# A change to a kernel

A Trainium2 kernel in raw Bass. Each change is traced through the code before it is run; then its result is given, and at the end why.

## The inputs

From the reference program:

~~~python
D_MODEL = 1024
BATCH = 1
SEQ = 1024
DEPTH = 1
D_MIX = D_MODEL
M_HEADS = 4
M_DH = 96
M_W = M_HEADS * M_DH
M_CHUNK = 64
M_CONV = 4
A_HEADS = 6
A_KV = 2
A_DH = 64
A_W = A_HEADS * A_DH
A_KVW = A_KV * A_DH
WINDOW = 128
S_HEADS = 4
S_DH = 64
S_W = S_HEADS * S_DH
S_BLOCK = 128
EPS = 1e-6
SPLITS = (M_W, M_W, M_HEADS, M_HEADS, M_W,
          A_W, A_KVW, A_KVW, A_W,
          S_W, S_W, S_W, S_W)
N_IN = int(sum(SPLITS))
OFFSETS = tuple(int(o) for o in np.cumsum(SPLITS)[:-1])
DEPTH_2 = 2
N_EVEN = (DEPTH_2 + 1) // 2
N_ODD = DEPTH_2 // 2
NSA_HEADS = 8
HEAD_DIM = 64
KV_GROUPS = 2
HEADS_PER_GROUP = NSA_HEADS // KV_GROUPS
N_BRANCH = 3
CMP_BLOCK = 32
CMP_STRIDE = 16
CMP_HIDDEN = 128
SEL_BLOCK = 64
SEL_TOPK = 8
WINDOW_2 = 512
Q_BLOCK = 128
FORCE_BONUS = 1e4
NEG = -1e30
POOL_WIDTH = D_MODEL // 2
POOL_WINDOWS = (2, 4, 8, 16)
POOL_GROUPS = len(POOL_WINDOWS)
POOL_GROUP_DIM = POOL_WIDTH // POOL_GROUPS
NSA_WIDTH = NSA_HEADS * HEAD_DIM
CONV_WIDTH = 31
def setup_inputs(seed=0):
    out = dict(first_inputs(seed))
    for name, value in second_inputs(seed + 1).items():
        if name != "x":
            out[name + "_2"] = value
    return out
def setup_inputs(seed=0):
    import zlib
    import numpy as np
    out = dict(_drawn_inputs(seed))
    spreads = {}
    factors = {'g_post': 2.948,
     'm_conv_b': 6.396,
     'm_b_i': 64.0,
     'm_norm_g': 4.623,
     'm_skip': 7.615,
     'a_sinks': 43.937,
     'cmp_pos_k_2': 29.645,
     'conv_b_pw1_2': 6.078,
     'conv_b_dw_2': 3.332,
     'conv_ln_b_2': 6.388,
     'conv_b_pw2_2': 3.951,
     'cmp_pos_v_2': 3.131}
    for name, (base, spread) in spreads.items():
        noise = np.random.default_rng([zlib.crc32(name.encode()), seed]).standard_normal(out[name].shape)
        drawn = base * np.exp(spread * noise) if base else spread * noise
        out[name] = __import__('jax').numpy.asarray(drawn.astype(out[name].dtype))
    for name, factor in factors.items():
        out[name] = (out[name] * factor).astype(out[name].dtype)
    return out
~~~

## The kernel

This version passes the check below. Parts that the changes do not touch are left out, as marked.

~~~python
import concourse.bass as bass
from concourse import mybir
from contextlib import ExitStack
F32 = mybir.dt.float32
F32R = mybir.dt.float32r
ALU = mybir.AluOpType
ACT = mybir.ActivationFunctionType
AX = mybir.AxisListType
P = 128
S = 1024
D = 1024
KC = D // P
TB = S // P
# ... lines 14 to 16 left out
BIGF = 3e38
M_H, M_D, M_CONV = 4, 96, 4
# ... lines 19 to 27 left out
VGW = M_W + 2 * M_H
N_H, N_G, N_D = 8, 2, 64
N_CMP = 63
FF = 2816
FC = FF // P
CONV_W = 31
GC = 256
G_N = FF // GC
G_T = 3 * G_N
SLOT = KC * VGW
(V_C, V_BMOD, V_GPRE, V_GPOST, V_MIX, V_FFN, V_BPW1, V_BDW, V_LNG, V_LNB, V_BPW2) = (
    0, 8, 32, 40, 48, 64, 80, 96, 104, 112, 120)
V_WDW, V_FINAL = 128, 376
V_CW, V_CB, V_NG, V_SKIP, V_PS = 384, 400, 404, 408, 412
V_POS = 416
N_COLS = 448
class Signals:
    pass
class Unit:
    pass
def build(nc, x, c, w_mod, b_mod, g_pre, g_post, w_in, m_conv_w, m_conv_b, m_wq, m_wk, m_b_i, m_b_f,
          m_norm_g, m_skip, a_sinks, w_out, mix_norm_2, ffn_norm_2, nsa_w_in_2, cmp_pos_k_2,
          cmp_pos_v_2, cmp_k_w1_2, cmp_k_w2_2, cmp_v_w1_2, cmp_v_w2_2, pool_w_2, pool_scale_2,
          mix_w_out_2, conv_w_pw1_2, conv_b_pw1_2, conv_w_dw_2, conv_b_dw_2, conv_ln_g_2,
# ... lines 52 to 81 stand in the diff
        def part(a, shape=None, parts=P):
            n = 1
            for s_ in shape:
                n *= s_
            v = big[0:parts, a:a + n]
            if len(shape) == 2:
                return v.rearrange("p (a b) -> p a b", a=shape[0])
            if len(shape) == 3:
                return v.rearrange("p (a b c) -> p a b c", a=shape[0], b=shape[1])
            return v
        mod_sum = part(KC * D, (3 * D,))
        az = part(0, (3, S))
        sz = part(3072, (2, S))
# ... lines 95 to 100 left out
        first_rows = part(16384, (4, S))
# ... lines 102 to 112 left out
        mrow = part(21908, (3, TB), 4)
        mst = part(21932, (4, TB, M_H))
        second_rows = ht[:, 4:8, :]
# ... lines 116 to 142 stand in the diff
        sg = part(16624, (S,))
# ... lines 144 to 148 left out
        s.small_in = sem("small_in")
# ... lines 150 to 174 left out
        s.g_out = sem("g_out")
# ... lines 176 to 186 left out
        s.e_done = sem("e_done")
# ... lines 188 to 190 left out
        s.exp_done = sem("exp_done")
        s.o_free = sem("o_free")
# ... lines 193 to 214 left out
        s.ht_ready = sem("ht_ready")
# ... lines 216 to 221 stand in the diff
        s.cmp_h2 = sem("cmp_h2")
        s.cmp_copied = sem("cmp_copied")
# ... lines 224 to 232 left out
        g_free = [sem("g_free0"), sem("g_free1")]
# ... lines 234 to 274 left out
        J_OUT = J_IN2 + 4 + 4 + 4
        J_NIN = J_OUT + 8
# ... lines 277 to 280 left out
        def n_slope(h):
            return 2.0 ** (-(h + 1))
        def unit(kind, i, h, q, k, w, v, dist=None, slope=1.0, gate=None, g=0, first=True, last=True):
            un = Unit()
            un.kind, un.i, un.h, un.q, un.k, un.w, un.v = kind, i, h, q, k, w, v
            un.dist, un.slope, un.gate, un.g = dist, slope, gate, g
            un.block = ("swa", "stick").index(kind) * TB + i if kind in ("swa", "stick") else 2 * TB + i
            un.first, un.last = first, last
            return un
        def rows_of(half):
            return slice(64 * half, 64 * half + 64)
        swa_units, stick_units, nsa_units = [], [], []
        for i in range(TB):
            for h in range(A_H):
# ... lines 295 to 297 left out
                swa_units.append(unit(
                    "swa", i, h, aq[rows_of(half), c_, P * i:P * i + P], ak[rows_of(half), P * b0:P * b0 + w], w,
                    lambda b, b0=b0, half=half: av[:, b0 + b, 64 * half:64 * half + 64],
                    swa_bias[:, 256 * h + 256 - w:256 * h + 256], 1.0))
            for h in range(S_H):
                half, c_ = h % 2, h // 2
                w = P * (i + 1)
# ... lines 305 to 331 stand in the diff
        N_PAR = 21
        N_F, N_PW = (0, FC + KC), FC
        N_A = (0, FC)
        N_DOWN = (8, 8 + 8 * G_N)
        LAST = 1 + 3 * (G_N - 1) + 1
        POOL_CONV, PE_CONV = (0, 3), 5
        VECTOR_CONV = [n for n in range(KC) if n not in POOL_CONV and n != PE_CONV]
# ... lines 339 to 347 stand in the diff
            def load(dst, src, arrived):
                sp.dma_start(dst, src).then_inc(arrived, 16)
# ... lines 350 to 352 left out
            def rows(v, n, w=P):
# ... lines 354 to 376 left out
            load(r3[28:32, :], pool_scale_2[0].rearrange("(a b) -> a b", b=P), s.par_in)
            for i, pos in enumerate((cmp_pos_k_2, cmp_pos_v_2)):
                load(r4[16 * i:16 * i + 16, :], pos[0].rearrange("(i two) d -> i (two d)", two=2), s.par_in)
# ... lines 380 to 387 stand in the diff
                for dst, src in pairs:
                    load(dst, src, w_ready[t % 2])
            def joined(t, src, pieces):
                w, at, pairs = tile_of(t, KC, sum(n for _, n in pieces)), 0, []
# ... lines 392 to 482 left out
        def _(pe):
# ... lines 484 to 551 left out
            def attention(units, n0, lag):
                N = len(units)
                for i in range(N + lag + 1):
                    if i < N:
                        un, n = units[i], n0 + i
                        if i >= 2:
                            pe.wait_ge(s.l_done, n - 1)
                        for a in range(0, un.w, 512):
                            e = min(512, un.w - a)
                            last = mm(ps[:, 1024 * (n % 2) + a:1024 * (n % 2) + a + e], un.q, un.k[:, a:a + e],
                                      start=True, stop=True)
                        last.then_inc(s.s_done, 1)
                    if 0 <= i - lag < N:
                        un, n = units[i - lag], n0 + i - lag
                        pe.wait_ge(s.e_done, n + 1)
                        if n >= 1:
                            pe.wait_ge(s.pt_copied, n)
                        row = weights_row(n)
                        for a in range(0, un.w, P):
                            e = min(P, un.w - a)
                            last = pe.transpose(ps[0:e, 2048 + a:2048 + a + P], row[:, a:a + e], ident[:, :])
                        last.then_inc(s.pt_done, 1)
                    if i - lag - 1 >= 0:
                        un, n = units[i - lag - 1], n0 + i - lag - 1
                        pe.wait_ge(s.pt_copied, n + 1)
                        if un.block >= 2 and un.h == 0 and un.first:
                            pe.wait_ge(s.o_free, un.block - 1)
                        half, c_ = un.h % 2, un.h // 2
                        o = bank(6 + un.block % 2)[64 * half:64 * half + 64, P * c_:P * c_ + P]
                        blocks = (un.w + P - 1) // P
                        for b in range(blocks):
                            e = min(P, un.w - P * b)
                            last = mm(o, un.v(b), sc[0:e, 2 + n % 2, P * b:P * b + P],
                                      start=un.first and un.h < 2 and b == 0, stop=un.last and b == blocks - 1,
                                      skip_group_check=True)
                        last.then_inc(s.pv_done, 1)
# ... lines 588 to 692 left out
            def compressed_tokens(kv):
                for g in range(2):
                    pe.wait_ge(s.cmp_hid, 2 * kv + g + 1)
                    if kv:
# ... lines 697 to 705 stand in the diff
                t = T_NIN + at
# ... lines 707 to 712 left out
                else:
                    wide(t, 256, 0, P, 2, norm=2 if at == 0 else None)
                used()
                if at in (2, 5):
# ... lines 717 to 723 stand in the diff
            wp = slot(T_POOL)[:, 0:512].rearrange("p (g e) -> p g e", g=4)
# ... lines 725 to 859 left out
        def _(a):
            f = a.activation
            chained = [0]
            def chain(ins):
                chained[0] += 1
                ins.then_inc(s.act_chain, 1)
                a.wait_ge(s.act_chain, chained[0])
# ... lines 867 to 885 left out
            for k in range(KC):
                a.wait_ge(s.h_mul, k + 1)
                f(ht[:, k, :], ht[:, k, :], ACT.Identity, bias=misc[:, 16 + k:17 + k]).then_inc(s.h_ok, 1)
            def copy_out(j, jobs):
                for outs, m, per, stride, pieces, funcs, scale in jobs:
                    a.wait_ge(s.g_out, j + 1)
                    src = bank(2 * (j % 2), 2)[0:m, :]
                    for i, (o, func) in enumerate(zip(outs, funcs)):
                        piece = src
                        if per:
# ... lines 896 to 902 stand in the diff
                return j
            w8 = A_D ** -0.5
            cp = lambda o, fn=ACT.Copy, sc_=1.0, m=P: ([o], m, 0, 0, None, [fn], sc_)
            jobs = [cp(aq[:, i, :], sc_=w8) for i in range(3)]
# ... lines 907 to 914 left out
            def copy_pt(n, un):
# ... lines 916 to 919 left out
                blocks = (un.w + P - 1) // P
                f(sc[0:e, 2 + n % 2, 0:P * blocks], ps[0:e, 2048:2048 + P * blocks], ACT.Copy).then_inc(s.pt_copied, 1)
            def soft_attention(units, n0):
                N = len(units)
                for i in range(N + LAG):
                    if i < N:
                        un, n = units[i], n0 + i
# ... lines 927 to 934 stand in the diff
            def stick_attention(units, n0):
                N = len(units)
                for i in range(N + LAG_STICK):
                    if i < N:
                        un, n = units[i], n0 + i
                        a.wait_ge(s.s_done, n + 1)
                        if i >= 2:
                            a.wait_ge(s.e_done, n - 1)
# ... lines 943 to 994 left out
            f(mst[:, 3], mst[:, 2], ACT.Sqrt, bias=EPS, scale=1.0 / M_D).then_inc(s.ms_root, 1)
            stage(a, "mlstm_out")
            for k in range(KC):
                j = J_OUT + k
                copy_out(j, [cp(ht[:, k, :])])
                a.wait_ge(g_free[j % 2], j // 2 + 1)
                square(1, k, ht)
            root(1)
            stage(a, "y_1")
# ... lines 1004 to 1016 stand in the diff
                    a.wait_ge(s.cmp_h2, 2)
                for g in range(2):
                    f(hid[:, g, 0:N_CMP], ps[:, 2048 + 512 * g:2048 + 512 * g + N_CMP], ACT.Gelu_apprx_tanh,
                      bias=hbias[:, kv:kv + 1]).then_inc(s.cmp_hid, 1)
            for kv, pairs in enumerate((pairs_k, pairs_v)):
                j = J_NIN + kv
                a.wait_ge(s.g_out, j + 1)
                src = bank(2 * (j % 2), 2)
                for g in range(2):
                    rows = slice(64 * g, 64 * g + 64)
                    f(pairs[0:64, g, :], src[rows, :], ACT.Copy)
                    last = f(pairs[64:128, g, 0:S - 1], src[rows, 1:S], ACT.Copy)
                last.then_inc(g_free[j % 2], 1)
            hidden_values(0)
# ... lines 1031 to 1043 stand in the diff
                f(ht[:, 4 + g, :], ps[:, 2048 + 1024 * (g % 2):3072 + 1024 * (g % 2)], ACT.Copy,
                  scale=cols[:, V_PS + g:V_PS + g + 1]).then_inc(s.pool_copied, 1)
            stage(a, "mixer_turned")
            def product_squares(n, j0):
                for k in range(KC):
                    j = j0 + k
                    a.wait_ge(g_free[j % 2], j // 2 + 1)
# ... lines 1051 to 1111 left out
        def _(v):
# ... lines 1113 to 1115 left out
            def chain(ins):
                chained[0] += 1
                ins.then_inc(s.dve_chain, 1)
                v.wait_ge(s.dve_chain, chained[0])
# ... lines 1120 to 1136 left out
            v.tensor_copy(cols[:, :], ps[:, 0:N_COLS]).then_inc(s.cols_ok, 1)
            def turned(k):
                v.wait_ge(s.tr_done, k + 2)
# ... lines 1140 to 1146 stand in the diff
                w = slot(k)[:, 0:3 * D]
                if k == 0:
                    ts(mod_sum, w, misc[:, 8:9], None, mul).then_inc(s.w_used, 1)
                else:
                    v.wait_ge(s.w_used, k)
                    stt(mod_sum, w, misc[:, 8 + k:9 + k], mod_sum, mul, add).then_inc(s.w_used, 1)
# ... lines 1153 to 1160 left out
            def scaled(src, g0, dst, gains=cols, made=s.h_ok):
                for k in range(KC):
                    stt(dst[:, k, :], src[:, k, :], gains[:, g0 + k:g0 + k + 1], sc[:, 3, :], mul, mul).then_inc(made, 1)
# ... lines 1164 to 1167 left out
            def block_out(un, n):
# ... lines 1169 to 1226 stand in the diff
                    if 0 <= i - 1 < N:
                        divided(n0 + i - 1, units[i - 1])
                    e = i - LAG - 2
                    if e >= 0 and block_end(units, e):
                        block_out(units[e], n0 + e)
# ... lines 1232 to 1342 left out
            def first_added(k):
                chain(stt(ht[:, k, :], ht[:, k, :], misc[:, 48 + k:49 + k], sc[:, 3, :], mul, mul))
                tt(xt[:, k, :], xt[:, k, :], ht[:, k, :], add).then_inc(s.x_add, 1)
            added_and_squared(2, first_added)
            root(2)
            stage(v, "x_1")
# ... lines 1349 to 1368 stand in the diff
                def put(k):
                    j = j0 + k
                    v.wait_ge(s.g_out, j + 1)
                    src = bank(2 * (j % 2), 2)
                    if bias is None:
                        ins = tt(xt[:, k, :], src, xt[:, k, :], add)
                    else:
                        ins = stt(xt[:, k, :], src, cols[:, bias + k:bias + k + 1], xt[:, k, :], add, add)
# ... lines 1377 to 1382 stand in the diff
                t = T_F[l] + q
                v.wait_ge(w_ready[t % 2], i * 48 + arrives[t])
                raw = slot(t)[:, 0:KC * GC]
                v.tensor_copy(w_part[0][:, t % 2, :], raw).then_inc(s.w_hi, 1)
                v.wait_ge(s.w_hi, i * 6 + (G_T * l + q + 1))
                tt(w_part[1][:, t % 2, :], raw, w_part[0][:, t % 2, :].bitcast(F32), sub).then_inc(s.w_split, 1)
# ... lines 1389 to 1481 left out
        def _(g):
            chained = [0]
            def chain(ins):
                chained[0] += 1
                ins.then_inc(s.pool_chain, 1)
                g.wait_ge(s.pool_chain, chained[0])
# ... lines 1488 to 1540 left out
            g.iota(pw_rc, [[1, 16]], base=1, channel_multiplier=0, allow_small_or_imprecise_dtypes=True)\
                .then_inc(s.pw_made, 1)
# ... lines 1543 to 1549 stand in the diff
                w = 2 ** (gi_ + 1)
                src, step = u[:, gi_, :], 1
                for k in range(gi_ + 1):
                    dst = (ta, tb)[k % 2]
# ... lines 1554 to 1560 stand in the diff
                chain(g.tensor_tensor(u[:, gi_, 16:16 + S], src[:, 16:16 + S], u[:, gi_, 16:16 + S], ALU.subtract))
            g.nop().then_inc(s.pool_d, 1)
# ... lines 1563 to 1592 left out
    arrays, args = {}, []
# ... lines 1594 to 1597 left out
    for i, (shape, dtype) in enumerate(_OUTS):
# ... lines 1599 to 1603 left out
~~~

## The check

Each version is built for the chip and then run in the instruction-level simulator with its race detector on. The run must end, and the outputs must be finite and agree with the reference within bounds. A version can fail by a data race, a semaphore race, a deadlock, NaN or inf, wrong values, a read of memory that it has not written, or a refusal by the build. The simulator fills memory that was never written with NaN and refuses most reads of bytes that still belong to an earlier tile. The race detector takes semaphore waits and drains, with what follows from them, as order. Queue order serves between TensorE's matmuls and transposes, except in the row-tile case below; on another engine it does not order a compute instruction's write after an earlier compute instruction's read, whatever the distance. It also counts as data races, when nothing orders them, two engines on one PSUM bank and 32-partition quadrant, reads included; two matmuls from different row tiles of one tiling mode into one bank and quadrant; and two Pool instructions in which different Q7 cores both read or both write the same 16 partitions, the cores being counted from each operand's start partition. A wait on an engine's compute instruction covers its earlier compute instructions. Most reads of SBUF or PSUM bytes last written under another tensor's name are refused, padding included.

## Change 1, to the kernel above

~~~diff
--- before.py
+++ after.py
@@ -52,30 +52,47 @@
           conv_ln_b_2, conv_w_pw2_2, conv_b_pw2_2, ffn_w_gate_2, ffn_w_up_2, ffn_w_down_2,
           final_norm_2, out):
     with ExitStack() as ctx:
-        def sb(name, shape):
-            return ctx.enter_context(nc.sbuf_tensor(name, shape, F32))
+        base = (nc.sbuf_base + 31) // 32 * 32
+        ARENA = 212480
+        ctx.enter_context(nc.sbuf_tensor("arena", [P, ARENA // 4], F32))
+        def place(name, shape, offset, dtype=F32):
+            size = 4
+            for n in shape[1:]:
+                size *= n
+            assert offset + size <= ARENA, name
+            return nc.alloc_sbuf_tensor_at(name, shape, dtype, offset=base + offset)
         def sem(name):
             return ctx.enter_context(nc.semaphore(name))
-        xt = sb("xt", [P, KC, S])
-        ring = sb("ring", [P, 2, SLOT])
-        sc = sb("sc", [P, 4, S])
-        cols = sb("cols", [P, N_COLS])
-        ident = sb("ident", [P, P])
-        ones = sb("ones", [P, P])
-        with ExitStack() as other:
-            ht = other.enter_context(nc.sbuf_tensor("ht", [P, KC, S], F32))
-            big = other.enter_context(nc.sbuf_tensor("big", [P, FC * S], F32))
-            dists = other.enter_context(nc.sbuf_tensor("dists", [P, S + 640], F32))
-            tri = other.enter_context(nc.sbuf_tensor("tri", [P, P], F32))
-        h_part = [ctx.enter_context(nc.sbuf_tensor("h_" + part_, [P, KC, S], F32R)) for part_ in ("high", "low")]
-        w_part = [ctx.enter_context(nc.sbuf_tensor("w_" + part_, [P, 2, KC * GC], F32R)) for part_ in ("high", "low")]
-        act_part = [ctx.enter_context(nc.sbuf_tensor("act_" + part_, [P, 2, 2, S], F32R)) for part_ in ("high", "low")]
+        A_RING = 4 * KC * S
+        A_SC = A_RING + 4 * 2 * SLOT
+        A_SMALL = A_SC + 4 * 4 * S
+        A_MAIN = A_SMALL + 4352
+        A_BIG = A_MAIN + 4 * KC * S
+        A_DISTS = A_BIG + 4 * FC * S
+        xt = place("xt", [P, KC, S], 0)
+        qt = place("qt", [P, N_H, S], 0, F32R)
+        ring = place("ring", [P, 2, SLOT], A_RING)
+        sc = place("sc", [P, 4, S], A_SC)
+        cols = place("cols", [P, N_COLS], A_SMALL)
+        ident = place("ident", [P, P], A_SMALL + 1792)
+        ones = place("ones", [P, P], A_SMALL + 2304)
+        stat = place("stat", [P, 16, 4], A_SMALL + 2816)
+        misc = place("misc", [P, 288], A_SMALL + 3072)
+        ht = place("ht", [P, KC, S], A_MAIN)
+        big = place("big", [P, FC * S], A_BIG)
+        dists = place("dists", [P, S + 640], A_DISTS)
+        tri = place("tri", [P, P], A_DISTS + 4 * (S + 640))
+        kt = place("kt", [P, 8, S], A_BIG, F32R)
+        kc = place("kc", [P, 4, 64], A_BIG + 4 * 22240, F32R)
+        h_part = [place("h_" + part_, [P, KC, S], A_MAIN + 32768 * p_, F32R) for p_, part_ in enumerate(("high", "low"))]
+        w_part = [place("w_" + part_, [P, 2, KC * GC], A_MAIN + 65536 + 16384 * p_, F32R)
+                  for p_, part_ in enumerate(("high", "low"))]
+        act_part = [place("act_" + part_, [P, 2, 2, S], A_MAIN + 98304 + 16384 * p_, F32R)
+                    for p_, part_ in enumerate(("high", "low"))]
         PASSES = ((0, 0), (1, 0), (0, 1))
         swa_bias = dists[:, 0:256 * A_H]
         causal = dists[:, 0:S]
         band = dists[:, S:S + 640]
-        stat = sb("stat", [P, 16, 4])
-        misc = sb("misc", [P, 256])
         ps = ctx.enter_context(nc.psum_tensor("ps", [P, 4096], F32))
         def bank(b, n=1):
             return ps[:, 512 * b:512 * (b + n)]
@@ -116,27 +133,28 @@
         left = sc[:, 0:2, :]
         mkt = ht[0:M_D, 0:4, :]
         mk = ht[:, 4:7, :].rearrange("p a b -> p (a b)").rearrange("p (t h d) -> p t h d", t=TB, h=M_H)
-        nq = part(0, (4, S))
-        ks = part(6144, (S,))
-        kw = part(7168, (S,))
-        vs = part(8192, (TB, P))
-        vw = part(9216, (TB, P))
-        u = part(10240, (4, S + 16))
-        no = part(14400, (4, S))
-        pairs_k = part(14400, (2, S))
-        pairs_v = part(16448, (2, S))
-        tg = part(18496, (2, S))
-        ng = part(20544, (TB, 24))
-        kcmp = part(20736, (N_CMP + 1,))
-        vcmp = part(20800, (N_G, N_D), N_CMP)
-        hid = part(20928, (2, N_CMP + 1))
-        hbias = part(21056, (2,))
-        cdist = part(21060, (TB, N_CMP))
-        force = part(21568, (TB, 16))
-        imp = part(21696, (16 * 6,))
-        psum_p = part(21792, (2, 68))
-        w2s = misc[:, 64:192].rearrange("p (w d) -> p w d", w=2)
-        pw_rc = part(22064, (16,))
+        vs = part(8192, (TB, N_G, N_D + 1))
+        vw = part(9232, (TB, N_G, N_D + 1))
+        u = part(10272, (4, S + 16))
+        no = part(14432, (4, S))
+        pairs_k = part(14432, (2, S))
+        pairs_v = part(16480, (2, S))
+        tg = part(18528, (2, S))
+        ng = part(20576, (TB, 24))
+        vb = part(20768, (N_G, P))
+        hid = part(21024, (2, N_CMP + 1))
+        hbias = part(21152, (2,))
+        cdist = part(21156, (TB, N_CMP))
+        force = part(21664, (TB, 16))
+        imp = part(21792, (16 * 6,))
+        psum_p = part(21888, (2, 68))
+        pw_rc = part(22024, (16,))
+        den = part(22040, (4, 4))
+        flat_ht = ht[:, :, :].rearrange("p a b -> p (a b)")
+        crow = flat_ht[:, 2112:2624].rearrange("p (g n) -> p g n", g=2)
+        oacc = flat_ht[:, 2624:3648].rearrange("p (i n) -> p i n", i=2)
+        pt = sc[:, 2:4, :].rearrange("p a b -> p (a b)")
+        w2k, w2v = misc[:, 64:192], misc[:, 192:256]
         zp = part(0, (KC, S + CONV_W - 1))
         zc = part(8432, (KC, S))
         tap_diag = sc[:, :, :].rearrange("p a b -> p (a b)")[:, 0:CONV_W * P].rearrange("p (t n) -> p t n", t=CONV_W)
@@ -216,6 +234,20 @@
         s.ht_done = sem("ht_done")
         s.ht_copied = sem("ht_copied")
         s.pw_made = sem("pw_made")
+        s.x_spilled = sem("x_spilled")
+        s.x_back = sem("x_back")
+        s.q_high = sem("q_high")
+        s.k_high = sem("k_high")
+        s.n_scored = sem("n_scored")
+        s.n_biased = sem("n_biased")
+        s.n_exp = sem("n_exp")
+        s.c_exp = sem("c_exp")
+        s.c_normed = sem("c_normed")
+        s.n_turned = sem("n_turned")
+        s.n_copied = sem("n_copied")
+        s.n_summed = sem("n_summed")
+        s.o_taken = sem("o_taken")
+        s.o_made = sem("o_made")
         s.cmp_h1 = sem("cmp_h1")
         s.cmp_bias = sem("cmp_bias")
         s.cmp_hid = sem("cmp_hid")
@@ -305,27 +337,41 @@
                 stick_units.append(unit(
                     "stick", i, h, sq[rows_of(half), c_, P * i:P * i + P], sk[rows_of(half), c_, 0:w], w,
                     lambda b, h=h: sv[:, b, 64 * h:64 * h + 64]))
-            for kind in ("cmp", "win", "sel"):
-                for h in range(N_H):
-                    g, c_ = h // 4, h % 4
-                    cols_ = slice(64 * g, 64 * g + 64)
-                    q = nq[rows_of(g), c_, P * i:P * i + P]
-                    branch = ("cmp", "sel", "win").index(kind)
-                    args = dict(slope=n_slope(h), gate=ng[:, i, 3 * h + branch:3 * h + branch + 1], g=g,
-                                first=kind == "cmp", last=kind == "sel")
-                    if kind == "cmp":
-                        un = unit(kind, i, h, q, kcmp[rows_of(g), 0:N_CMP], N_CMP,
-                                  lambda b, g=g: vcmp[:, g, :], cdist[:, i, :], **args)
-                    elif kind == "win":
-                        b0 = max(0, i - 4)
-                        w = P * (i + 1 - b0)
-                        un = unit(kind, i, h, q, kw[rows_of(g), P * b0:P * b0 + w], w,
-                                  lambda b, b0=b0, cols_=cols_: vw[:, b0 + b, cols_], band[:, 640 - w:640], **args)
-                    else:
-                        w = P * (i + 1)
-                        un = unit(kind, i, h, q, ks[rows_of(g), 0:w], w,
-                                  lambda b, cols_=cols_: vs[:, b, cols_], tg[:, g, 0:w], **args)
-                    nsa_units.append(un)
+        def nsa_table():
+            units, banks, pieces, turns, rows = [], [0] * 4, 0, 0, 0
+            for i in range(TB):
+                for br, kind in enumerate(("cmp", "win", "sel")):
+                    for h in range(0, N_H, 4 if kind == "cmp" else 1):
+                        un = Unit()
+                        un.kind, un.br, un.i, un.h, un.g, un.n = kind, br, i, h, h // 4, len(units)
+                        un.b0 = max(0, i - 4) if kind == "win" else 0
+                        un.blocks = 2 if kind == "cmp" else i + 1 - un.b0
+                        un.w = 256 if kind == "cmp" else P * un.blocks
+                        wide = 2 if i >= 4 else 1
+                        bank_ = (un.n * wide) % 4
+                        un.at = 512 * bank_
+                        un.bank_free = max(banks[bank_:bank_ + wide])
+                        banks[bank_:bank_ + wide] = [un.n + 1] * wide
+                        un.first, un.last = un.h % 4 == 0, kind == "cmp" or un.h % 4 == 3
+                        un.pieces = [(a, min(4, un.blocks - a)) for a in range(0, un.blocks, 4)]
+                        un.piece = pieces
+                        pieces += len(un.pieces)
+                        un.row = rows
+                        rows += kind != "cmp"
+                        units.append(un)
+            last_of = [max(un.n for un in units if un.i == i) for i in range(TB)]
+            turn_of = []
+            for step in range(len(units) + 8):
+                if 0 <= step - 2 < len(units):
+                    units[step - 2].turn = turns
+                    turns += len(units[step - 2].pieces)
+                if step - 6 in last_of:
+                    turn_of.append(turns)
+                    turns += 1
+            soft = [un for un in units if un.kind != "cmp"]
+            return units, soft, last_of, turn_of
+        nsa_units, nsa_soft, nsa_last, nsa_turn = nsa_table()
+        N_NSA = len(nsa_units)
         N_SWA = len(swa_units)
         N_FIRST = N_SWA + len(stick_units)
         LAG, LAG_STICK = 2, 3
@@ -339,9 +385,10 @@
         H_MUL = {0: 0, 3: 8, 5: 16, 6: 24}
         H_OK = {0: 0, 2: 8, 3: 16, 4: 24, 5: 32, 6: 40, 7: 48}
         def weights_row(n):
-            return (first_rows if n < N_FIRST else second_rows)[:, n % 4, :]
+            return first_rows[:, n % 4, :]
         def block_end(units, i):
             return i == len(units) - 1 or units[i + 1].i != units[i].i
+        x_kept = nc.dram_tensor("x_kept", [P, KC, S], F32)[:, :, :]
         block = ctx.enter_context(nc.Block())
         @block.sync
         def _(sp):
@@ -380,8 +427,9 @@
             load(misc[0:4, 0:1], m_b_i[0].rearrange("(h o) -> h o", o=1), s.small_in)
             load(misc[0:4, 1:2], m_b_f[0].rearrange("(h o) -> h o", o=1), s.small_in)
             load(misc[:, 2:8], a_sinks[0:1, :].to_broadcast([P, A_H]), s.small_in)
-            load(w2s[:, 0, :], cmp_k_w2_2[0], s.small_in)
-            load(w2s[:, 1, :], cmp_v_w2_2[0], s.small_in)
+            load(w2k[:, 0:64], cmp_k_w2_2[0], s.small_in)
+            load(w2k[:, 64:128], cmp_k_w2_2[0], s.small_in)
+            load(w2v, cmp_v_w2_2[0], s.small_in)
             def tile(t, *pairs):
                 if t >= 2:
                     sp.wait_ge(*freed(t))
@@ -697,9 +745,9 @@
                         pe.wait_ge(s.cmp_copied, g + 1)
                     o = (3584, 3136)[g]
                     if kv == 0:
-                        last = mm(ps[0:64, o:o + N_CMP], w2s[:, 0, :], hid[:, g, 0:N_CMP], start=True, stop=True)
+                        last = mm(ps[:, o:o + N_CMP], w2k, hid[:, g, 0:N_CMP], start=True, stop=True)
                     else:
-                        last = mm(ps[0:N_CMP, o:o + 64], hid[:, g, 0:N_CMP], w2s[:, 1, :], start=True, stop=True)
+                        last = mm(ps[0:N_CMP, o:o + 64], hid[:, g, 0:N_CMP], w2v, start=True, stop=True)
                     last.then_inc(s.cmp_h2, 1)
             sums_made = 0
             for at, kind in enumerate(NIN_TILES):
@@ -717,7 +765,71 @@
                     compressed_tokens(at // 5)
             assert j[0] == J_MIX
             stage(pe, "mixer_in")
-            attention(nsa_units, N_FIRST, LAG)
+            def n_scores(un):
+                if un.bank_free:
+                    pe.wait_ge(s.n_biased, un.bank_free)
+                for r in range(4 if un.kind == "cmp" else 1):
+                    q = qt[:, un.h + r, P * un.i:P * un.i + P]
+                    if un.kind == "cmp":
+                        for part_ in range(2):
+                            last = mm(ps[:, un.at + 64 * r:un.at + 64 * r + 64], q, kc[:, 2 * part_ + un.g, :],
+                                      start=part_ == 0, stop=part_ == 1)
+                    else:
+                        for a in range(0, un.w, 512):
+                            e, k0 = min(512, un.w - a), P * un.b0 + a
+                            for part_ in range(2):
+                                last = mm(ps[:, un.at + a:un.at + a + e], q,
+                                          kt[:, 4 * (un.br - 1) + 2 * part_ + un.g, k0:k0 + e],
+                                          start=part_ == 0, stop=part_ == 1)
+                last.then_inc(s.n_scored, 1)
+            def n_turns(un):
+                if un.kind == "cmp":
+                    pe.wait_ge(s.c_normed, 2 * un.i + un.g + 1)
+                    row = crow[:, un.g, :]
+                else:
+                    pe.wait_ge(s.n_exp, un.row + 1)
+                    row = ht[:, 4 + un.row % 4, :]
+                for m, (a, blocks) in enumerate(un.pieces):
+                    t = un.turn + m
+                    if t >= 2:
+                        pe.wait_ge(s.n_copied, t - 1)
+                    for b in range(blocks):
+                        last = pe.transpose(ps[:, 2048 + 512 * (t % 2) + P * b:2048 + 512 * (t % 2) + P * b + P],
+                                            row[:, P * (a + b):P * (a + b) + P], ident[:, :])
+                    last.then_inc(s.n_turned, 1)
+            def n_values(un):
+                o = bank(6 + un.g)
+                if un.first and un.i + un.br:
+                    pe.wait_ge(s.o_taken, 2 * (3 * un.i + un.br - 1) + un.g + 1)
+                for m, (a, blocks) in enumerate(un.pieces):
+                    pe.wait_ge(s.n_copied, un.turn + m + 1)
+                    for b in range(blocks):
+                        weights = pt[:, 512 * ((un.piece + m) % 4) + P * b:512 * ((un.piece + m) % 4) + P * b + P]
+                        if un.kind == "cmp":
+                            last = mm(o[:, P * b:P * b + P], weights, vb[:, un.g, :], start=b == 0, stop=True,
+                                      skip_group_check=True)
+                        else:
+                            r, at = un.h % 4, a + b
+                            last = mm(o[:, 65 * r:65 * r + 65], weights, (vw, vs)[un.br - 1][:, un.b0 + at, un.g, :],
+                                      start=r == 0 and at == 0, stop=at == un.blocks - 1, skip_group_check=True)
+                    last.then_inc(s.n_summed, 1)
+            def n_heads(i):
+                t = nsa_turn[i]
+                pe.wait_ge(s.o_made, i + 1)
+                pe.wait_ge(s.n_copied, t - 1)
+                for c_ in range(4):
+                    last = pe.transpose(ps[:, 2048 + 512 * (t % 2) + P * c_:2048 + 512 * (t % 2) + P * c_ + P],
+                                        oacc[:, i % 2, P * c_:P * c_ + P], ident[:, :])
+                last.then_inc(s.n_turned, 1)
+            for step in range(N_NSA + 6):
+                if step < N_NSA:
+                    n_scores(nsa_units[step])
+                if 0 <= step - 2 < N_NSA:
+                    n_turns(nsa_units[step - 2])
+                if 0 <= step - 3 < N_NSA:
+                    n_values(nsa_units[step - 3])
+                if step - 6 in nsa_last:
+                    n_heads(nsa_last.index(step - 6))
             stage(pe, "mixer_attended")
             need(T_POOL)
             pe.wait_ge(s.pool_d, 1)
@@ -896,7 +1008,7 @@
                             piece = src[:, 0:per * stride].rearrange("p (b n) -> p b n", b=per)
                             piece = piece[:, :, pieces[i][0]:pieces[i][1]]
                         if len(o.shape) == 4:
-                            piece = piece.rearrange("p b (h d) -> p b h d", h=M_H)
+                            piece = piece.rearrange("p b (h d) -> p b h d", h=o.shape[2])
                         last = f(o, piece, func, scale=scale)
                     last.then_inc(g_free[j % 2], 1)
                     j += 1
@@ -927,8 +1039,7 @@
                         a.wait_ge(s.l_done, n + 1)
                         r = stat[:, n % 16, :]
                         row = weights_row(n)[:, 0:un.w]
-                        if un.kind == "swa":
-                            f(r[:, 3:4], misc[:, 2 + un.h:3 + un.h], ACT.Exp, bias=r[:, 0:1])
+                        f(r[:, 3:4], misc[:, 2 + un.h:3 + un.h], ACT.Exp, bias=r[:, 0:1])
                         f(row, row, ACT.Exp, bias=r[:, 0:1], scale=-1.0, accum_out=r[:, 1:2]).then_inc(s.exp_done, 1)
                     if i >= LAG:
                         copy_pt(n0 + i - LAG, units[i - LAG])
@@ -1004,13 +1115,23 @@
             for k in range(KC):
                 a.wait_ge(s.x_add, k + 1)
                 square(2, k, xt)
+            a.dma_start(x_kept, xt[:, :, :]).then_inc(s.x_spilled, 16)
             root(2)
             stage(a, "x_1")
             def queries(j, i):
                 a.wait_ge(s.g_out, j + 1)
+                if i == 0:
+                    a.wait_ge(s.x_spilled, 16)
                 src = bank(2 * (j % 2), 2)
-                f(nq[0:64, i, :], src[0:64, :], ACT.Copy, scale=N_D ** -0.5 / n_slope(i))
-                f(nq[64:128, i, :], src[64:128, :], ACT.Copy, scale=N_D ** -0.5 / n_slope(i + 4)).then_inc(g_free[j % 2], 1)
+                f(qt[0:64, i, :], src[0:64, :], ACT.Copy, scale=N_D ** -0.5 / n_slope(i)).then_inc(s.q_high, 1)
+                f(qt[64:128, 4 + i, :], src[64:128, :], ACT.Copy, scale=N_D ** -0.5 / n_slope(i + 4)).then_inc(s.q_high, 1)
+            def keys(j, br):
+                a.wait_ge(s.g_out, j + 1)
+                src = bank(2 * (j % 2), 2)
+                for g in range(2):
+                    for half in range(2):
+                        last = f(kt[64 * half:64 * half + 64, 4 * br + g, :], src[64 * g:64 * g + 64, :], ACT.Copy)
+                last.then_inc(s.k_high, 1)
             def hidden_values(kv):
                 a.wait_ge(s.cmp_bias, kv + 1)
                 if kv:
@@ -1031,13 +1152,46 @@
             for i in range(4):
                 queries(J_NIN + 2 + i, i)
             hidden_values(1)
-            j = copy_out(J_NIN + 6, [cp(ks), cp(kw)])
-            jobs = [([vs[:, 2 * i:2 * i + 2, :], vw[:, 2 * i:2 * i + 2, :], ng[:, 2 * i:2 * i + 2, :]], P, 2, 512,
+            keys(J_NIN + 6, 1)
+            keys(J_NIN + 7, 0)
+            j = J_NIN + 8
+            jobs = [([vs[:, 2 * i:2 * i + 2, :, 0:N_D], vw[:, 2 * i:2 * i + 2, :, 0:N_D], ng[:, 2 * i:2 * i + 2, :]], P, 2, 512,
                      [(0, 128), (128, 256), (256, 280)], [ACT.Copy, ACT.Copy, ACT.Sigmoid], 1.0) for i in range(4)]
             jobs += [cp(u[:, i, 16:S + 16]) for i in range(4)]
             assert copy_out(j, jobs) == J_MIX
             stage(a, "mixer_in")
-            soft_attention(nsa_units, N_FIRST)
+            def n_exps(un):
+                a.wait_ge(s.n_biased, un.n + 1)
+                r = stat[:, un.n % 16, :]
+                if un.kind == "cmp":
+                    for m in range(4):
+                        row = crow[:, un.g, 64 * m:64 * m + N_CMP]
+                        last = f(row, row, ACT.Exp, bias=r[:, m:m + 1], scale=-1.0)
+                    last.then_inc(s.c_exp, 1)
+                else:
+                    row = ht[:, 4 + un.row % 4, 0:un.w]
+                    f(row, row, ACT.Exp, bias=r[:, 0:1], scale=-1.0).then_inc(s.n_exp, 1)
+            def n_copies(un):
+                for m, (_, blocks) in enumerate(un.pieces):
+                    t, p_ = un.turn + m, un.piece + m
+                    a.wait_ge(s.n_turned, t + 1)
+                    if p_ >= 4:
+                        a.wait_ge(s.n_summed, p_ - 3)
+                    f(pt[:, 512 * (p_ % 4):512 * (p_ % 4) + P * blocks],
+                      ps[:, 2048 + 512 * (t % 2):2048 + 512 * (t % 2) + P * blocks], ACT.Copy).then_inc(s.n_copied, 1)
+            for step in range(N_NSA + 6):
+                if step < N_NSA:
+                    n_exps(nsa_units[step])
+                if step == N_NSA:
+                    a.dma_start(xt[:, :, :], x_kept).then_inc(s.x_back, 16)
+                if 0 <= step - 2 < N_NSA:
+                    n_copies(nsa_units[step - 2])
+                if step - 6 in nsa_last:
+                    i = nsa_last.index(step - 6)
+                    t = nsa_turn[i]
+                    a.wait_ge(s.n_turned, t + 1)
+                    f(no[:, :, P * i:P * i + P],
+                      bank(4 + t % 2).rearrange("p (c t) -> p c t", c=4), ACT.Copy).then_inc(s.n_copied, 1)
             stage(a, "mixer_attended")
             for g in range(4):
                 a.wait_ge(s.pool_mm, g + 1)
@@ -1140,7 +1294,7 @@
                 v.tensor_copy(xt[:, k, :], bank(2 + 2 * (k % 2), 2)).then_inc(s.tr_free, 1)
             added_and_squared(0, turned)
             v.wait_ge(s.cols_ok, 1)
-            v.wait_ge(s.small_in, 80)
+            v.wait_ge(s.small_in, 96)
             v.wait_ge(s.c_act, 1)
             for k in range(KC):
                 v.wait_ge(w_ready[k % 2], arrives[k])
@@ -1169,58 +1323,40 @@
                 src = bank(6 + un.block % 2)
                 t = slice(P * un.i, P * un.i + P)
                 v.wait_ge(s.pv_done, n + 1)
-                if un.kind == "sel":
-                    ins = v.tensor_copy(no[:, :, t], src.rearrange("p (c t) -> p c t", c=4))
-                else:
-                    z = (az if un.kind == "swa" else sz)[:, :, t]
-                    ins = tt(z, src[:, 0:P * z.shape[1]].rearrange("p (c t) -> p c t", t=P), z, mul)
-                ins.then_inc(s.o_free, 1)
+                z = (az if un.kind == "swa" else sz)[:, :, t]
+                tt(z, src[:, 0:P * z.shape[1]].rearrange("p (c t) -> p c t", t=P), z, mul).then_inc(s.o_free, 1)
             def divided(n, un):
                 r = stat[:, n % 16, :]
                 row = weights_row(n)[:, 0:un.w]
-                v.wait_ge(s.exp_done, n - (N_FIRST - N_SWA if n >= N_FIRST else 0) + 1)
-                if un.kind == "swa":
-                    chain(tt(r[:, 1:2], r[:, 1:2], r[:, 3:4], add))
-                if un.kind == "cmp" and un.i == 0:
-                    chain(ts(r[:, 1:2], r[:, 1:2], 1e-30, None, mx))
+                v.wait_ge(s.exp_done, n + 1)
+                chain(tt(r[:, 1:2], r[:, 1:2], r[:, 3:4], add))
                 chain(v.reciprocal(r[:, 2:3], r[:, 1:2]))
-                if un.kind == "cmp":
-                    prob = psum_p[:, un.g, 4:4 + N_CMP]
-                    if un.h % 4 == 0:
-                        chain(ts(prob, row, r[:, 2:3], None, mul))
-                    else:
-                        chain(stt(prob, row, r[:, 2:3], prob, mul, add))
-                if un.gate is not None:
-                    ts(row, row, r[:, 2:3], un.gate, mul, mul).then_inc(s.e_done, 1)
-                else:
-                    ts(row, row, r[:, 2:3], None, mul).then_inc(s.e_done, 1)
-            def selection(un):
-                pp = psum_p[:, un.g, :]
+                ts(row, row, r[:, 2:3], None, mul).then_inc(s.e_done, 1)
+            def selection(i, g):
+                w = P * (i + 1)
+                pp = psum_p[:, g, :]
                 i0, i1, top, rep = (imp[:, 16 * a_:16 * a_ + 16] for a_ in range(4))
                 chain(v.tensor_reduce(i0, pp[:, 4:68].rearrange("p (j n) -> p j n", n=4)[:, :, 0:3], AX.X, add))
                 chain(tt(i1, pp[:, 7:68:4], pp[:, 3:64:4], add))
                 chain(stt(i0, i1, 0.5, i0, mul, add))
-                chain(tt(i0, i0, force[:, un.i, :], add))
+                chain(tt(i0, i0, force[:, i, :], add))
                 chain(v.max(top[:, 0:8], i0))
                 chain(v.match_replace(rep, top[:, 0:8], i0, -BIGF))
                 chain(ts(rep, rep, -2e38, NEG, ALU.is_gt, mul))
-                nb = 2 * (un.i + 1)
-                chain(tt(tg[:, un.g, 0:un.w].rearrange("p (b n) -> p b n", b=nb),
-                         causal[:, P * (7 - un.i):P * (7 - un.i) + un.w].rearrange("p (b n) -> p b n", b=nb),
+                nb = 2 * (i + 1)
+                chain(tt(tg[:, g, 0:w].rearrange("p (b n) -> p b n", b=nb),
+                         causal[:, P * (7 - i):P * (7 - i) + w].rearrange("p (b n) -> p b n", b=nb),
                          rep[:, 0:nb].unsqueeze(2).to_broadcast([P, nb, 64]), add))
             def soft_attention(units, n0):
                 N = len(units)
                 for i in range(N + LAG + 2):
                     if i < N:
                         un, n = units[i], n0 + i
-                        if un.kind == "sel" and un.h % 4 == 0:
-                            selection(un)
                         v.wait_ge(s.s_done, n + 1)
                         if i >= 4:
                             v.wait_ge(s.pt_done, n - 3)
                         r = stat[:, n % 16, :]
-                        first = misc[:, 56 + un.h:57 + un.h] if un.kind == "swa" else (
-                            1e20 if un.kind == "cmp" else BIGF)
+                        first = misc[:, 56 + un.h:57 + un.h]
                         v.tensor_tensor_reduce(weights_row(n)[:, 0:un.w], un.dist,
                                                ps[:, 1024 * (n % 2):1024 * (n % 2) + un.w],
                                                -un.slope, first, add, ALU.min, r[:, 0:1]).then_inc(s.l_done, 1)
@@ -1349,20 +1485,112 @@
             scaled(xt, V_MIX, ht)
             v.wait_ge(s.pw_made, 1)
             v.reciprocal(pw_rc, pw_rc)
-            for kv in range(2):
+            def queries_low(j, i):
+                src = bank(2 * (j % 2), 2)
+                v.wait_ge(s.q_high, 2 * i + 1)
+                stt(qt[64:128, i, :], src[0:64, :], N_D ** -0.5 / n_slope(i), qt[0:64, i, :].bitcast(F32), mul, sub)
+                v.wait_ge(s.q_high, 2 * i + 2)
+                stt(qt[0:64, 4 + i, :], src[64:128, :], N_D ** -0.5 / n_slope(i + 4), qt[64:128, 4 + i, :].bitcast(F32),
+                    mul, sub).then_inc(g_free[j % 2], 1)
+            def keys_low(j, br, count):
+                src = bank(2 * (j % 2), 2)
+                v.wait_ge(s.k_high, count)
+                for g in range(2):
+                    rows = slice(64 * g, 64 * g + 64)
+                    for half in range(2):
+                        ins = tt(kt[64 * half:64 * half + 64, 4 * br + 2 + g, :], src[rows, :],
+                                 kt[rows, 4 * br + g, :].bitcast(F32), sub)
+                ins.then_inc(g_free[j % 2], 1)
+            def compressed_bias(kv):
                 v.wait_ge(s.cmp_h1, kv + 1)
                 v.tensor_copy(hbias[:, kv:kv + 1], ps[:, 3072:3073]).then_inc(s.cmp_bias, 1)
-                for g in range(2):
-                    v.wait_ge(s.cmp_h2, 2 * kv + g + 1)
-                    src = ps[:, (3584, 3136)[g]:(3648, 3200)[g]]
-                    if kv == 0:
-                        ins = v.tensor_copy(kcmp[64 * g:64 * g + 64, 0:N_CMP], src[0:64, 0:N_CMP])
-                    else:
-                        ins = v.tensor_copy(vcmp[:, g, :], src[0:N_CMP, :])
-                    ins.then_inc(s.cmp_copied, 1)
+            v.memset(kc[:, :, :].bitcast(F32), 0.0)
+            chain(v.memset(vb, 0.0))
+            compressed_bias(0)
+            queries_low(J_NIN + 2, 0)
+            queries_low(J_NIN + 3, 1)
+            for g in range(2):
+                v.wait_ge(s.cmp_h2, g + 1)
+                src = ps[:, (3584, 3136)[g]:(3584, 3136)[g] + N_CMP]
+                chain(v.tensor_copy(kc[:, g, 0:N_CMP], src))
+                tt(kc[:, 2 + g, 0:N_CMP], src, kc[:, g, 0:N_CMP].bitcast(F32), sub).then_inc(s.cmp_copied, 1)
+            queries_low(J_NIN + 4, 2)
+            queries_low(J_NIN + 5, 3)
+            compressed_bias(1)
+            keys_low(J_NIN + 6, 1, 1)
+            keys_low(J_NIN + 7, 0, 2)
+            for g in range(2):
+                v.wait_ge(s.cmp_h2, 3 + g)
+                src = ps[:, (3584, 3136)[g]:(3648, 3200)[g]]
+                v.tensor_copy(vb[0:N_CMP, g, 0:64], src[0:N_CMP, :])
+                v.tensor_copy(vb[64:64 + N_CMP, g, 64:128], src[0:N_CMP, :]).then_inc(s.cmp_copied, 1)
             v.memset(psum_p, 0.0)
+            v.memset(vs[:, :, :, N_D:N_D + 1], 1.0)
+            v.memset(vw[:, :, :, N_D:N_D + 1], 1.0)
             stage(v, "mixer_in")
-            soft_attention(nsa_units, N_FIRST)
+            chain(v.memset(crow, 0.0))
+            def n_biases(un):
+                v.wait_ge(s.n_scored, un.n + 1)
+                r = stat[:, un.n % 16, :]
+                if un.kind == "cmp":
+                    if un.i:
+                        v.wait_ge(s.n_turned, nsa_units[un.n - 18].turn + 1)
+                    for m in range(4):
+                        ins = v.tensor_tensor_reduce(
+                            crow[:, un.g, 64 * m:64 * m + N_CMP], cdist[:, un.i, :],
+                            ps[:, un.at + 64 * m:un.at + 64 * m + N_CMP], -n_slope(un.h + m), 1e20, add, ALU.min,
+                            r[:, m:m + 1])
+                else:
+                    if un.row >= 4:
+                        before = nsa_soft[un.row - 4]
+                        v.wait_ge(s.n_turned, before.turn + len(before.pieces))
+                    dist = band[:, 640 - un.w:640] if un.kind == "win" else tg[:, un.g, 0:un.w]
+                    ins = v.tensor_tensor_reduce(ht[:, 4 + un.row % 4, 0:un.w], dist, ps[:, un.at:un.at + un.w],
+                                                 -n_slope(un.h), BIGF, add, ALU.min, r[:, 0:1])
+                ins.then_inc(s.n_biased, 1)
+            def c_normed(un):
+                n = 2 * un.i + un.g
+                row = crow[:, un.g, :].rearrange("p (r n) -> p r n", r=4)[:, :, 0:N_CMP]
+                d = den[:, un.g, :]
+                v.wait_ge(s.c_exp, n + 1)
+                chain(v.tensor_reduce(d, row, AX.X, add))
+                if un.i == 0:
+                    chain(ts(d, d, 1e-30, None, mx))
+                chain(v.reciprocal(d, d))
+                tt(row, row, d.unsqueeze(2).to_broadcast([P, 4, N_CMP]), mul).then_inc(s.c_normed, 1)
+                v.wait_ge(s.c_normed, n + 1)
+                chain(v.tensor_reduce(psum_p[:, un.g, 4:4 + N_CMP], row.rearrange("p r n -> p n r"), AX.X, add))
+            def n_outs(un):
+                v.wait_ge(s.n_summed, un.piece + len(un.pieces))
+                o = oacc[:, un.i % 2, 256 * un.g:256 * un.g + 256].rearrange("p (r d) -> p r d", r=4)
+                gate = ng[:, un.i, 12 * un.g + (0, 2, 1)[un.br]:12 * un.g + 12:3]
+                src = bank(6 + un.g)
+                if un.kind == "cmp":
+                    if un.i >= 2:
+                        v.wait_ge(s.n_turned, nsa_turn[un.i - 2] + 1)
+                    tt(o, src[:, 0:256].rearrange("p (r d) -> p r d", r=4), gate.unsqueeze(2).to_broadcast([P, 4, N_D]),
+                       mul).then_inc(s.o_taken, 1)
+                else:
+                    d = den[:, 2 + un.g, :]
+                    src = src[:, 0:260].rearrange("p (r n) -> p r n", r=4)
+                    chain(v.reciprocal(d, src[:, :, N_D]))
+                    chain(tt(d, d, gate, mul))
+                    for m in range(4):
+                        ins = stt(o[:, m, :], src[:, m, 0:N_D], d[:, m:m + 1], o[:, m, :], mul, add)
+                    ins.then_inc(s.o_taken, 1)
+                    if un.kind == "sel" and un.g == 1:
+                        v.wait_ge(s.o_taken, 6 * un.i + 6)
+                        v.nop().then_inc(s.o_made, 1)
+            for step in range(N_NSA + 5):
+                if step < N_NSA:
+                    un = nsa_units[step]
+                    n_biases(un)
+                    if un.kind == "win" and un.h in (1, 3):
+                        selection(un.i, un.h // 2)
+                if 0 <= step - 1 < N_NSA and nsa_units[step - 1].kind == "cmp":
+                    c_normed(nsa_units[step - 1])
+                if 0 <= step - 4 < N_NSA and nsa_units[step - 4].last:
+                    n_outs(nsa_units[step - 4])
             stage(v, "mixer_attended")
             stage(v, "mixer_turned")
             def add_product(j0, bias, norm):
@@ -1377,6 +1605,7 @@
                     ins.then_inc(g_free[j % 2], 1)
                 added_and_squared(norm, put)
                 root(norm)
+            v.wait_ge(s.x_back, 16)
             add_product(J_MIX, None, 3)
             stage(v, "x_2")
             def split_tile(l, i, q):
@@ -1543,7 +1772,7 @@
             chain(g.memset(u[:, :, 0:16], 0.0))
             stage(g, "mixer_in")
             ta = ht[:, 0:2, :].rearrange("p a b -> p (a b)")
-            tb = ht[:, 2:4, :].rearrange("p a b -> p (a b)")
+            tb = flat_ht[:, 1056:2096]
             chain(g.memset(ta[:, 0:16], 0.0))
             chain(g.memset(tb[:, 0:16], 0.0))
             for gi_ in range(4):
@@ -1554,7 +1783,7 @@
                     chain(g.tensor_tensor(dst[:, 16:16 + S], src[:, 16:16 + S], src[:, 16 - step:16 - step + S], ALU.add))
                     src, step = dst, 2 * step
                 rcw = pw_rc[:, 0:w]
-                tw = misc[:, 192:192 + w]
+                tw = misc[:, 256:256 + w]
                 chain(g.tensor_scalar(tw, rcw, float(w), 1.0, ALU.mult, ALU.max))
                 chain(g.tensor_tensor(src[:, 16:16 + w], src[:, 16:16 + w], tw, ALU.mult))
                 chain(g.tensor_scalar(src[:, 16:16 + S], src[:, 16:16 + S], 1.0 / w, 1.0, ALU.mult, ALU.mult))
~~~

### Trace

**Step 1, the hunks.**
- Allocation: fixed `place` offsets in an arena. `qt` lies over `xt`; `kt` and `kc` lie in `big`.
- Parts of `big`, `crow`/`oacc` in `ht`, `pt` in `sc[:, 2:4]`, and `w2k`/`w2v` in `misc`.
- Fourteen new semaphores.
- `nsa_table` replaces the NSA units; DRAM `x_kept` is added.
- Sync: three w2 loads. PE: duplicated `w2k`, then new scores, turns, values and heads.
- ACT: 4-D copy shape, spill and reload, queries/keys high, exps and copies.
- DVE: `small_in` 96, low parts, biases, normalising, outs, `x_back` wait.
- Pool: `tb` at 1056, `tw` at `misc[256:]`.

**Step 2, space.** SLOT = 8·392 = 3136. A_RING 32768, A_SC 57856, A_SMALL 74240, A_MAIN 78592, A_BIG 111360, A_DISTS 201472; `tri` ends at 208640. `act_part` ends at 78592+131072 = 209664, below 212480. `misc` ends at 3072+1152 = 4224 of 4352. `kc` ends at 200320+1024 = 201344, before `dists`. The Trainium skill's SBUF page leaves 224−16 KiB = 212992 bytes, so 512 bytes remain for the base. The base value is not printed.

**Step 3, parts of `big`.** `kt` 0–8192, `vs` to 9232, `vw` to 10272, `u` to 14432, `no` to 18528, `tg` to 20576, `ng` to 20768, `vb` to 21024, `hid` to 21152, `cdist` to 21660, `force` to 21792, `imp` to 21888, `psum_p` to 22024, `pw_rc` to 22040, `den` to 22056. `pairs_v` ends at 18528. Can `pw_rc`, which now overlaps `mst` (21932–22060), be written too early? The Pool lines before the iota are left out. The next printed Pool write is `u`, in bytes which the first layer may also use, so this stays a small risk.

**Step 4, is `stage` an ordering point?** Its body is left out. Pool's `memset(ta[:, 0:16])` follows `stage(g, "mixer_in")` directly, in `ht` bytes that PE matmuls have just read; the starting code passes, so `stage` must order engines. DVE's `memset(crow)` stands after the same stage. PE's reads of `no` after `stage(..., "mixer_attended")` rely on the same property.

**Step 5, `qt` over `xt`.** ACT spills after `x_add` 8, and `queries` with i = 0 waits `x_spilled` 16. DVE's `scaled` reads of `xt` feed the projection matmuls behind `g_out`, so they are finished. DVE writes its low halves only after `q_high`, hence after the spill. All 8 planes and both halves get written under `qt`. The reload is issued at step 144, after `n_biased` 144, which follows `n_scored` 144 and every `qt` read. DVE waits `x_back` 16 before `add_product`.

**Step 6, operands.** Heads 0–3 hold high in partitions 0–63 and low in 64–127; heads 4–7 the reverse. `kt` high and low planes are duplicated over both halves, so two passes give (qh+ql)·(kh+kl). `keys(J_NIN+6, 1)` is the selected branch and scores use `4*(un.br-1)` with sel = br 2: plane 4. The window uses plane 0. Values `(vw, vs)[br-1]` and gates `(0, 2, 1)[br]` match. Each `stt`/`tt` has one PSUM input.

**Step 7, projection phase.** `g_free` moves from ACT to DVE for J_NIN+2..7, one increment per job. ACT reads quadrants 2–3 while DVE reads 0–1; DVE's second read waits for `q_high` 2i+2. `cmp_copied` still increments once per g. The first k copy is chained before its low part. Small loads: 3+3 = 6, or 96. Tile order is partly unseen; DVE's order (bias 0, queries 0–1, k tokens, queries 2–3, bias 1, keys, v tokens) fits compressed tokens after tiles 2 and 5. No cycle appears in the printed waits.

**Step 8, score banks.** There are 18 units per i, 144 in all. For i < 4, width ≤512 uses bank n%4. Unit 4 waits `n_biased` 1. At n = 72, banks 0–1 were last used by 68 and 69, so the wait is 70. n = 73 takes banks 2–3 and waits 72. n = 74 waits 73. n = 143 waits 142. No score bank is shared with a pending DVE read.

**Step 9, turns and copies.** The table assigns turn(step−2) and then the head turn(step−6), in PE's and ACT's order. Turn t waits `n_copied` t−1, which covers t−2 in the same bank. Could the head turn deadlock behind a two-piece unit? At PE step s it needs the first copy of unit s−2 in ACT step s. That needs `n_biased` for s, from scores already issued, and `n_summed` for a piece of unit s−4, issued at PE step s−1. It proceeds. `pt` slot p%4 waits `n_summed` p−3.

**Step 10, value banks.** With only the first matmul of bank 6+g starting, PSUM rules make a cleared column overwrite and then accumulate. The 65-wide regions end at 260, and compressed b = 1 follows the same rule. Window g = 0 at i = 0 waits `o_taken` 1; sel g = 1 at i = 0 waits 4; the next i's cmp g = 1 waits 6, produced at DVE step 21 while PE needs it at step 22. `o_made` follows `o_taken` 6i+6. The loops reach unit 143 and its head at PE step 149.

**Step 11, rows and DVE hazards.** Is `ht[:, 4+row%4]` overwritten early? `n_turned` of row−4 closes that, crossing compressed units correctly. `crow` waits for unit n−18. Its column 63 stays zero, as does row 63/127 of `vb`, so the padded transpose adds nothing. `c_normed` for units 18i and 18i+1 runs by steps 18i+1 and 18i+2, before selection at 18i+3 and 18i+5. Overwriting `tg` after DVE's own earlier reads is covered by the selection's chained waits. `oacc` in-place updates follow two chained instructions. Empty rows at i = 0 get the 1e-30 clamp.

**Step 12, Pool and heads.** `ta` uses 0–1040, `tb` 1056–2096, `crow` starts at 2112, and `oacc` ends at 3648, before plane 4. `tw` ends at 272 of 288. `oacc` column 64h transposes to half h%2, block h//2, the old layout of `no`.

**Step 13, kc padding.** Column 63 of `kc` is zeroed through an F32 view and then read as F32R. The bytes are written under the name `kc`; the Trainium skill does not say whether the builder objects to such a producer.

**Step 14, weighing.** No certain fault follows from the printed lines. Remaining risks are the base margin, the F32 memset, the early `pw_rc` write and unseen waits. The riskiest new access is the reuse of `xt` as `qt`, closed by `a.wait_ge(s.x_spilled, 16)` and `v.wait_ge(s.x_back, 16)`. The forecast is a pass.

Verdict before the run: it passes the check (chance of passing: 77 in 100).

### Result

The version passed the check. It also gave the right result on a Trainium2 chip.

## Why change 1 passed

A near version read memory that it had not written, or went out of bounds:

~~~text
RuntimeError: Attempt to read data for sbuf tensor kc_63 (id: 21) accessed memory that's potentially conflicting with
  - big_59 (line 63, 
~~~

From that version to this one:

~~~diff
--- before.py
+++ after.py
@@ -1505,4 +1505,6 @@
                 v.wait_ge(s.cmp_h1, kv + 1)
                 v.tensor_copy(hbias[:, kv:kv + 1], ps[:, 3072:3073]).then_inc(s.cmp_bias, 1)
+            v.memset(kc[:, :, :].bitcast(F32), 0.0)
+            chain(v.memset(vb, 0.0))
             compressed_bias(0)
             queries_low(J_NIN + 2, 0)
~~~

The easiest place to break was the padding of `kc` and `vb`, both placed in bytes of `big`. The copies fill `kc[:, g, 0:N_CMP]` and `kc[:, 2 + g, 0:N_CMP]`, 63 of 64 columns, yet the compressed score matmul reads `kc[:, 2 * part_ + un.g, :]`, all 64.

`v.memset(kc[:, :, :].bitcast(F32), 0.0)` writes column 63 under the name `kc` first. The near version lacks that line and `chain(v.memset(vb, 0.0))`. Its message has a read through `kc_63` refused because bytes still belong to `big_59`. The read is likely that matmul, though the message does not name the instruction. The deciding rule is the checker's: most reads of bytes last written under another tensor's name are refused, padding included.

DVE ignores score column 63, so that column alone would not alter a result. `vb` differs. Its value copies fill rows 0 to 62 with columns 0 to 63, and rows 64 to 126 with columns 64 to 127. The matmul reads all of `vb[:, un.g, :]`, so stale off-diagonal blocks would mix two heads. The zeroing prevents this; not run separately, since the near version stopped at `kc`. This version passed the check and gave the right result on the chip.

The trace in hindsight. The forecast was right. Steps 11 and 13 decide it: column 63 of `kc` is zeroed "under the name `kc`", and the padding of `vb` is zero. Step 9 is false in "`n_summed` for a piece of unit s−4": in the two-piece head case, the first copy of unit s−2 reuses the slot of a piece of unit s−5. For s = 95, unit 93's first piece follows two pieces of unit 92 and one of unit 91, so its slot was unit 90's. That sum is issued at PE step s−2, so no deadlock remains. The result settles the doubts about the 512-byte margin, the F32 memset of an F32R tensor, the early `pw_rc` write and the unseen waits. Step 4 rested on the left-out body of `stage`; steps 3 and 7 rested partly on left-out lines.

To carry over. When a change lays a new tensor over bytes of an older one, compare the full extent that each matmul reads with the extent that the copies write. Find the line that fills the padding and off-diagonal blocks, under the new name where the tensor has one.
